# A change to a kernel

A Trainium2 kernel in raw Bass. Each change is traced through the code before it is run; then its result is given, and at the end why.

## The inputs

From the reference program:

~~~python
D_MODEL = 2048
BATCH = 1
SEQ = 256
DEPTH = 2
CHUNK = 64
EPS = 1e-6
NEG = -1e30
CONV_K = 4
HD_A = 128
W_A = D_MODEL // 2
H_A = W_A // HD_A
LOOKBACK = 8
BAND = (LOOKBACK + 1) * CHUNK
REL_MAX = 256
H_B = 4
W_B = D_MODEL // 2
HD_B = W_B // H_B
FORGET_BIAS = 3.0
W_C = D_MODEL // 2
N_BLK_C = 8
BLK_C = W_C // N_BLK_C
C_RG = 8.0
HD_D = 128
W_D = D_MODEL // 2
H_D = W_D // HD_D
EV_SIZES = (W_A, W_A, W_A, W_A, W_B, W_B, W_B, W_B, W_B, 2 * H_B)
OD_SIZES = (W_C, W_C, W_D, W_D, W_D, W_D, H_D, H_D)
EV_IN = sum(EV_SIZES)
OD_IN = sum(OD_SIZES)
W_EV = W_A + W_B
W_OD = W_C + W_D
N_EVEN = (DEPTH + 1) // 2
N_ODD = DEPTH // 2
HEAD_DIM = 128
ROPE_THETA = 10000.0
NORM_EPS = 1e-6
A_HEADS = 8
A_WIDTH = A_HEADS * HEAD_DIM
DIL_CONFIGS = ((128, 1), (512, 4), (2048, 16))
B_HEADS = 4
B_VDIM = 2 * HEAD_DIM
B_WIDTH = B_HEADS * B_VDIM
Q_BLOCK = 128
C_HEADS = D_MODEL // HEAD_DIM
C_WIDTH = C_HEADS * HEAD_DIM
MOBA_BLOCK = 256
MOBA_TOPK = 3
MOBA_Q_CHUNK = 16
def setup_inputs(seed=0):
    out = dict(first_inputs(seed))
    for name, value in second_inputs(seed + 1).items():
        if name != "x":
            out[name + "_2"] = value
    return out
def setup_inputs(seed=0):
    import zlib
    import numpy as np
    out = dict(_drawn_inputs(seed))
    spreads = {}
    factors = {'ev_qn_gain': 8.0,
     'ev_kn_gain': 8.0,
     'ev_rel_bias': 4.407,
     'od_conv_c_b': 3.769,
     'od_gate_b': 5.857,
     'od_onorm': 3.052,
     'norm_ab_2': 5.453,
     'subln_ab_2': 8.0,
     'norm_c_2': 8.0,
     'final_norm_2': 2.839}
    for name, (base, spread) in spreads.items():
        noise = np.random.default_rng([zlib.crc32(name.encode()), seed]).standard_normal(out[name].shape)
        drawn = base * np.exp(spread * noise) if base else spread * noise
        out[name] = jnp.asarray(drawn.astype(out[name].dtype))
    for name, factor in factors.items():
        out[name] = (out[name] * factor).astype(out[name].dtype)
    return out
~~~

## The kernel

This version passes the check below. Parts that the changes do not touch are left out, as marked.

~~~python
from contextlib import ExitStack
import concourse.bass as bass
from concourse import mybir
import numpy as np
from collections import namedtuple
from itertools import accumulate, cycle
F32 = mybir.dt.float32
F32R = mybir.dt.float32r
ALU = mybir.AluOpType
ACT = mybir.ActivationFunctionType
AX = mybir.AxisListType.X
D = 2048
KT = 16
EPS = 1e-6
NEG = -1e30
NRAW = 8
# ... lines 17 to 23 stand in the diff
          "cos": 256, "sin": 256}
VEC = [("n0", 16), ("n1", 16), ("n2", 16), ("n3", 16), ("qg", 1), ("kg", 1), ("cw", 32), ("cb", 8),
       ("dw", 96), ("gb", 16), ("lam", 8), ("eps", 1), ("og", 1),
       ("low16", 32), ("own16", 32), ("eye16", 16)]
ROW = [("ifb", 8), ("alog", 8), ("dtb", 8), ("subln", 256)]
def offsets(parts):
    at, out = 0, {}
    for name, w in parts:
        out[name] = (at, w)
        at += w
    return out, at
COFF, CW = offsets([(n, CWIDTH[n]) for n in CONST])
VOFF, VW = offsets(VEC)
ROFF, RW = offsets(ROW)
def constants():
# ... lines 39 to 45 left out
    def packed(m):
        return np.concatenate([m[:128, :128], m[128:, :]], axis=1).astype(np.float32)
# ... lines 48 to 54 left out
    c["cos"] = np.concatenate([np.cos(ang), np.cos(ang)], axis=1).T
    c["sin"] = np.concatenate([np.sin(ang), -np.sin(ang)], axis=1).T
    return np.ascontiguousarray(np.concatenate([c[n].astype(np.float32) for n in CONST], axis=1))
# ... lines 58 to 134 left out
def program(nc, I, out):
    ctx = ExitStack()
    with ctx:
        def sb(name, cols, dt=F32, where=ctx):
            return where.enter_context(nc.sbuf_tensor(name, [128, cols], dt))
        def sem(name):
            return ctx.enter_context(nc.semaphore(name))
# ... lines 142 to 146 left out
        with ExitStack() as first:
            Y = sb("Y", 2 * D, F32, first)
        SEL, _ = sb("SEL", 768, F32R), sb("Y_REST", 2 * D - 768)
        XHL = sb("XHL", KT * 512, F32R)
        with ExitStack() as first:
            RAW = [sb(f"RAW{i}", 1024, F32, first) for i in range(NRAW)]
        WL = [sb(f"WL{i}", 1024, F32R) for i in range(NRAW)]
        WH = [sb(f"WH{i}", 1024, F32R) for i in range(NHL)]
# ... lines 155 to 157 left out
        S5 = sb("S5", 2048)
        S6 = sb("S6", 2048)
        S0 = sb("S0", 2048)
        with ExitStack() as first:
            S1, S2, S3, S4 = (sb(f"S{i}", 2048, F32, first) for i in range(1, 5))
        YHB, YLB, YHA, YLA = (sb(n, 2048, F32R) for n in ("YHB", "YLB", "YHA", "YLA"))
        ROWZ = sb("ROWZ", 256)
        S = [S0, S1, S2, S3, S4, S5, S6]
        ACC = [ctx.enter_context(nc.psum_tensor(f"ACC{i}", [128, 1024], F32)) for i in range(2)]
        PM = [ctx.enter_context(nc.psum_tensor(f"PM{i}", [128, 512], F32)) for i in range(4)]
# ... lines 168 to 183 left out
        X3, Y3 = two(X[:, :]), two(Y[:, :])
        XHL3 = XHL[:, :].rearrange("p (k c) -> p k c", k=KT)
        XH3, XL3 = XHL3[:, :, 0:256], XHL3[:, :, 256:512]
        YH8 = [x[:, :].rearrange("p (k c) -> p k c", k=8) for x in (YHA, YHB)]
        YL8 = [x[:, :].rearrange("p (k c) -> p k c", k=8) for x in (YLA, YLB)]
        gains = [vec(f"n{i}") for i in range(4)]
# ... lines 190 to 192 left out
        def row_at(layer):
            return ROWR if layer < 2 else S5[:, 1024:1280]
# ... lines 195 to 231 left out
        OFF = S5[:, 0:512].rearrange("p (h c) -> p h c", h=4)
        PT = S5[:, 512:2048].rearrange("p (h c) -> p h c", h=4)
        G = [x[:, 384 * i:384 * i + 384] for x in (XX, TN) for i in range(2)]
        QD, KD, VD, XC, AA, ZD = 0, 1, 2, 3, 4, 6
# ... lines 236 to 255 left out
        def conv_parts(c, i):
            name, b = CONV[c]
            slot, first = {"qd": (QD, 0), "kd": (KD, 8), "vd": (VD, 16), "xc": (XC, 0)}[name]
            for g in range(2):
                n = 4 * b + 2 * i + g
                w = vec("cw", 4 * n, 4 * n + 4) if name == "xc" else vec("dw", 4 * (first + n), 4 * (first + n) + 4)
# ... lines 262 to 304 left out
            return 8 <= a < 16
        def first_of_pair(a):
            return is_diff(a) and a % 2 == 0
        def gated_late(a):
            return 24 <= a < 32
        HO = list(accumulate(2 if is_diff(a) and a % 2 else 1 if gated_late(a) else 0 for a in range(40)))
        YG = list(accumulate(0 if is_diff(a) or gated_late(a) else 1 for a in range(40)))
        RC = list(accumulate(0 if is_diff(a) else 1 for a in range(40)))
        TURN = list(accumulate(0 if g >= 4 and first_of_pair(g - 4) else 1 for g in range(44)))
        def masked(a):
            return 2 * a + 2 if a < 8 else a + 9
        plan = {}
        def values_b(b):
            first = GW if b == 0 else 0
            return slice(VW3 * b + first - GW, VW3 * b + VW3 - GW), slice(first, VW3)
# ... lines 320 to 326 stand in the diff
            put(-1, "warm")
            for b in range(4):
                put(7 + b, "squares", b)
            put(11, "rms_a", 0)
            put(16.5, "rms_b", 0, 1)
        def rounds(steps, items, slot, every):
            for r in range(len(items) + len(steps) - 1):
                for i in reversed(range(len(steps))):
                    if 0 <= r - i < len(items):
                        put(slot + every * r, steps[i], items[r - i], 1)
        def heads_plan(first, slot, every):
            for r in range(11):
                for i, step in ((3, "pv"), (2, "pT"), (1, "scores"), (0, "qkT")):
                    if step == "qkT" and first >= 8:
                        continue
                    h = r - i + (first >= 8)
                    if 0 <= h < 8:
                        late = 1 if first == 24 and step[0] == "p" else 0
                        put(slot + every * r + late, step, first + h + (4 if step[0] == "p" else 0), 1)
                        if step == "scores":
                            put(slot + every * r, "rsum", first + h)
                            put(slot + every * r + 0.5, "normal", first + h)
# ... lines 349 to 449 left out
        def plan2(layer):
# ... lines 451 to 454 left out
            first = 8 + 16 * (layer - 2)
            if layer == 2:
                pairs_plan(L(2, "k0", 3) + 2)
            else:
                heads_plan(first, L(layer, "k0", 3) + 2, 4)
            heads_plan(first + 8, L(layer, "v1", 1) + 2, 4)
# ... lines 461 to 483 left out
        Y_AT, T_AT, FEW_BANK = {}, {}, None
        for slot in sorted(plan):
            for n, (step, item, wants) in enumerate(plan[slot]):
                got = tuple(next(banks) for _ in range(wants))
                plan[slot][n] = (step, item, got[0] if wants == 1 else got)
                if step in ("ty", "yT"):
                    Y_AT[item] = len(Y_AT) + 1
                if step == "ty":
                    T_AT[item] = len(T_AT) + 1
                if step == "few":
                    FEW_BANK = got[0]
        def around(p):
            return ([x for s in (p - 0.5,) for x in plan.get(s, ())], plan.get(p, ()))
        s_vec, s_con, s_warm, s_mask, s_lam, s_tab, s_gw, s_fin, s_out = (
# ... lines 498 to 504 stand in the diff
        s_hi, s_lo, s_mm, s_evA, s_evD = (sem(n) for n in ("s_hi", "s_lo", "s_mm", "s_evA", "s_evD"))
        s_part = sem("s_part")
        s_xt, s_xh, s_xl, s_sq, s_tot, s_root, s_rstd, s_diag, s_bc, s_row = (
            sem(n) for n in ("s_xt", "s_xh", "s_xl", "s_sq", "s_tot", "s_root", "s_rstd", "s_diag", "s_bc", "s_row"))
        s_yt, s_yh, s_yl, s_yg, s_nm, s_zT, s_gz, s_gm = (
            sem(n) for n in ("s_yt", "s_yh", "s_yl", "s_yg", "s_nm", "s_zT", "s_gz", "s_gm"))
        s_qsq, s_bm, s_nq, s_nqr, s_nqG, s_nqD = (sem(n) for n in ("s_qsq", "s_bm", "s_nq", "s_nqr", "s_nqG", "s_nqD"))
        s_gt, s_gd, s_ga, s_mdg, s_mbc, s_msc, s_md, s_ms, s_mo, s_ma = (
            sem(n) for n in ("s_gt", "s_gd", "s_ga", "s_mdg", "s_mbc", "s_msc", "s_md", "s_ms", "s_mo", "s_ma"))
        s_qkT, s_qk, s_sc, s_msk, s_mx, s_rc, s_mix, s_mixA, s_ex, s_pt, s_pts, s_pv, s_ho = (
            sem(n) for n in ("s_qkT", "s_qk", "s_sc", "s_msk", "s_mx", "s_rc", "s_mix", "s_mixA", "s_ex", "s_pt", "s_pts", "s_pv", "s_ho"))
        s_rot, s_dsq, s_sub, s_sln, s_lmd, s_lma, s_gn, s_seed, s_endD, s_endA, s_half = (
            sem(n) for n in ("s_rot", "s_dsq", "s_sub", "s_sln", "s_lmd", "s_lma", "s_gn", "s_seed", "s_endD", "s_endA", "s_half"))
        s_dt, s_dd, s_da, s_cx, s_cw, s_tap, s_silu = (sem(n) for n in ("s_dt", "s_dd", "s_da", "s_cx", "s_cw", "s_tap", "s_silu"))
        s_nsq, s_nt, s_nr, s_na, s_vt, s_vc = (sem(n) for n in ("s_nsq", "s_nt", "s_nr", "s_na", "s_vt", "s_vc"))
        s_one, s_sel, s_dgz, s_dgh, s_dgl, s_dgt, s_mdh, s_mdl, s_mdt, s_zc = (
            sem(n) for n in ("s_one", "s_sel", "s_dgz", "s_dgh", "s_dgl", "s_dgt", "s_mdh", "s_mdl", "s_mdt", "s_zc"))
        s_dg, s_pa, s_pe, s_pk, s_pc, s_pm, s_zero, s_am, s_tri, s_la = (
            sem(n) for n in ("s_dg", "s_pa", "s_pe", "s_pk", "s_pc", "s_pm", "s_zero", "s_am", "s_tri", "s_la"))
        s_neg = sem("s_neg")
        s_lx, s_lc, s_ly, s_ld, s_so, s_sd, s_sa, s_or, s_on, s_gd1 = (
            sem(n) for n in ("s_lx", "s_lc", "s_ly", "s_ld", "s_so", "s_sd", "s_sa", "s_or", "s_on", "s_gd1"))
        s_lg, s_li, s_lxg, s_le, s_lq, s_ls, s_zs, s_zg, s_zh, s_zl = (
            sem(n) for n in ("s_lg", "s_li", "s_lxg", "s_le", "s_lq", "s_ls", "s_zs", "s_zg", "s_zh", "s_zl"))
# ... lines 529 to 539 left out
        def landed(p):
            return s_raw[p % NRAW], 16 * (p // NRAW + 1)
        def split_parts(p):
            j, k0, nk = pieces[p]
            w = jobs[j].n
            src, hi, lo = (x[:, 0:nk * w] for x in (RAW[p % NRAW], WH[p % NHL], WL[p % NRAW]))
            if w < 128:
                both = WH[p % NHL][:, 0:2 * nk * w].rearrange("p (k h c) -> p k h c", k=nk, h=2)
                return src.rearrange("p (k c) -> p k c", k=nk), both[:, :, 0, :], both[:, :, 1, :]
            return src, hi, lo
        def splits_of(p):
            upto = [min(i + (LOOK if i else 1) + 1, NP, i + NHL) for i in range(NP)]
            return range(upto[p - 1] if p else 0, upto[p])
        def acc_of(j):
            if j in FEW:
                return [PM[FEW_BANK][:, :]]
            side = ACC[TURN_OF[j] % 2]
            return [side[:, 0:512], side[:, 512:1024]]
        def halves_of(j):
# ... lines 559 to 564 stand in the diff
        o3 = out.rearrange("(t p) c -> p t c", p=128)
        n_cos, n_dil = COFF["cos"][0], COFF["dilated"][0]
        block = ctx.enter_context(nc.Block())
        @block.sync
        def sync(e):
            def load_x(q):
                e.dma_start(X3[:, :, 512 * q:512 * q + 512], x_rows[:, :, 512 * q:512 * q + 512]).then_inc(s_x[q], 16)
            def load(p):
                j, k0, nk = pieces[p]
                dst = RAW[p % NRAW][:, 0:nk * jobs[j].n]
                if nk == 16:
                    src = I["few1"]
                elif jobs[j].n == VW3:
# ... lines 578 to 608 stand in the diff
                    e.wait_ge(s_evD, at_D(2, "k1", 3))
                    e.dma_start(C[:, n_cos:n_dil], I["const"][:, n_cos:n_dil]).then_inc(s_tab, 16)
                load(p)
                if p in (8, 10, 12, 14):
                    load_x((p - 8) // 2)
                if p == 16:
                    e.dma_start(C[:, 0:n_dil], I["const"][:, 0:n_dil]).then_inc(s_con, 16)
                if p == 18:
                    e.dma_start(RB[:, :], I["row"].partition_broadcast(128)).then_inc(s_con, 16)
            for t in range(2):
                for q in (1, 2, 3):
                    c = slice(512 * q, 512 * q + 512)
                    e.wait_ge(s_endD, 3 * t + q)
                    e.dma_start(o3[:, t, c], Y3[:, t, c]).then_inc(s_out, 16)
            e.wait_ge(s_out, 128)
        @block.tensor
        def tensor(e):
# ... lines 626 to 630 left out
            def products(p):
# ... lines 632 to 634 left out
                hi = WH[p % NHL][:, 0:nk * w].rearrange("p (k n) -> p k n", k=nk)
                lo = WL[p % NRAW][:, 0:nk * w].rearrange("p (k n) -> p k n", k=nk)
                first_k, last_k = (J.order[0] * 4, J.order[-1] * 4 + 3) if J.order else (0, 15)
                if p >= EARLY:
# ... lines 639 to 647 left out
                for kk in range(nk):
# ... lines 649 to 657 left out
                    else:
                        xh, xl = XH3[:, kt, :], XL3[:, kt, :]
                        pairs = XHL3[:, kt, :].rearrange("p (h t c) -> p h c t", h=2, t=2)
                        if j == J_OF[J.layer, {0: "va", 1: "qds"}.get(J.layer, "v0"), 0]:
                            e.wait_ge(s_xl, 16 * J.layer + kt + 1)
# ... lines 663 to 666 left out
                    elif p < EARLY:
                        e.wait_ge((s_hi0, s_hi)[kk], p + 1)
                        for t in range(2):
                            e.matmul(acc[t], xh[:, 128 * t:128 * t + 128], in_turn(hi[:, kk, :]), start=f, stop=False)
                            e.matmul(acc[t], xl[:, 128 * t:128 * t + 128], in_turn(hi[:, kk, :]), start=False, stop=False)
                        e.wait_ge((s_lo0, s_lo)[kk], p + 1)
                        for t in range(2):
                            m = e.matmul(acc[t], xh[:, 128 * t:128 * t + 128], in_turn(lo[:, kk, :]), start=False, stop=l)
                    elif J.mode == "tok":
                        wh, wl = in_turn(hi[:, kk, :]), in_turn(lo[:, kk, :])
# ... lines 677 to 682 left out
                    elif J.mode == "wide":
                        (wh0, wh1), (wl0, wl1) = ((w[:, kk, 0:128], w[:, kk, 128:256]) for w in (hi, lo))
# ... lines 685 to 688 left out
                    else:
                        for g in range(w // 128):
                            o = acc[g // 2][:, 256 * (g % 2):256 * (g % 2) + 256]
                            wh, wl = hi[:, kk, 128 * g:128 * g + 128], lo[:, kk, 128 * g:128 * g + 128]
# ... lines 693 to 696 left out
            def last_products():
                assert all(step not in steps for p in range(NP - TAIL, NP) for x in around(p) for step, _, _ in x)
                for t in range(2):
                    for p in range(NP - TAIL, NP):
                        j, k0, nk = pieces[p]
                        hi, lo = (x[:, :].rearrange("p (k n) -> p k n", k=nk) for x in (WH[p % NHL], WL[p % NRAW]))
                        o = acc_of(j)[t]
                        if t == 0:
                            e.wait_ge(s_lo, p + 1)
                        for kk in range(nk):
                            kt = k0 + kk
                            th, tl = (x[kt // 8][:, kt % 8, 128 * t:128 * t + 128] for x in (YH8, YL8))
                            wh, wl = in_turn(hi[:, kk, :]), in_turn(lo[:, kk, :])
                            e.matmul(o, th, wh, start=False, stop=False, skip_group_check=True)
                            e.matmul(o, th, wl, start=False, stop=False, skip_group_check=True)
                            m = e.matmul(o, tl, wh, start=False, stop=p == NP - 1 and kk == nk - 1, skip_group_check=True)
                        if t:
                            m.then_inc(s_mm)
                    if t == 0:
                        m.then_inc(s_half)
# ... lines 717 to 723 stand in the diff
                o = bank(b)
                for kk in range(2):
                    for t in range(2):
                        m = e.transpose(o[:, 256 * kk + 128 * t:256 * kk + 128 * t + 128],
                                        X3[:, t, 256 * q + 128 * kk:256 * q + 128 * kk + 128], ident)
                m.then_inc(s_xt)
                read_out[b] = (s_xl, 16 * layer + 2 * q + 2)
            def rms_b(layer, b):
                e.wait_ge(s_diag, layer + 1)
                e.matmul(bank(b)[:, 0:256], ones, row_at(layer), start=True, stop=True).then_inc(s_bc)
                read_out[b] = (s_row, layer + 1)
            def turn_rows(o, at, w, fold):
                for t in range(2):
                    m = e.matmul(o[:, w * t:w * t + w], at[:, 128 * t:128 * t + 128], fold, start=True, stop=True)
                return m
# ... lines 739 to 790 left out
            def pT(g, b):
                if g < 4:
                    e.wait_ge(s_ms, 5 * g + 2)
                    src = qk_slot(g)
                else:
# ... lines 796 to 799 left out
                    src = sc_slot(g)
                o = bank(b)
                for c, _, _ in BLK:
                    m = e.transpose(o[:, c:c + 128], src[:, c:c + 128], ident)
# ... lines 804 to 917 left out
            def level_x(item, bs):
# ... lines 919 to 922 left out
                for u in range(2):
# ... lines 924 to 926 left out
                    for i in range(4):
                        for lo, hi in spots(level):
                            m = e.matmul(blocks(o, hi, 0, lo)[:, i, :], blocks(AT, lo, u, hi)[:, i, :], blocks(TN, lo, u, lo)[:, i, :],
# ... lines 930 to 932 left out
            def level_y(item, bs):
                half, level = item
                for u in range(2):
# ... lines 936 to 938 left out
                    for i in range(4):
                        for lo, hi in spots(level):
                            m = e.matmul(blocks(o, lo, 0, hi)[:, i, :], blocks(XX, hi, u, lo)[:, i, :], blocks(TT, hi, u, hi)[:, i, :],
                                         start=True, stop=True, skip_group_check=True)
                            if level < 6:
                                m = e.matmul(blocks(o2, hi, 0, lo)[:, i, :], blocks(TT, hi, u, hi)[:, i, :], blocks(XX, hi, u, lo)[:, i, :],
# ... lines 945 to 990 left out
                    if step in steps:
                        steps[step](item, b)
            go(plan[-1])
            for p in range(NP - TAIL):
                before, after = around(p)
                go(before)
                products(p)
                go(after)
            last_products()
        @block.scalar
        def scalar(e):
            e.dma_start(VC[:, 0:16], I["vec"][:, 0:16]).then_inc(s_vec0, 16)
            def split(p):
                src, hi, lo = split_parts(p)
                if p < EARLY:
# ... lines 1006 to 1017 stand in the diff
                e.activation(hi, src, ACT.Copy).then_inc(s_hi)
            def evacuate(j, p):
                J, acc = jobs[j], acc_of(j)
                c = slice(512 * J.b, 512 * J.b + 512)
                if J.kind == "copy":
                    o, c = values_b(J.b) if J.name == "vb" else (c, slice(0, 512))
                    dst = tok({"vb": 2, "va": 5, "v0": 2, "v1": 5}[J.name])[:, 0, o]
                    e.wait_ge(s_mm, p + 1)
                    e.wait_ge(s_rstd, J.layer + 1)
                    if J.name == "vb" and J.b == 0:
                        e.wait_ge(s_gd, 1)
                    e.activation(dst, acc[0][:, c], ACT.Copy, scale=rstd[:, 0:1]).then_inc(s_evA)
                elif J.kind == "qk":
                    s, sums = (3, ssA[0]) if J.name == "qa" else (4, ssA[1])
                    for t in range(2):
# ... lines 1033 to 1040 left out
                elif J.kind == "gate":
# ... lines 1042 to 1045 left out
                    for t in range(2):
                        if i:
                            e.wait_ge(s_gm, 2 * (i - 1) + t + 1)
                        e.activation(gate_ring(J.layer, t), acc[t], ACT.Sigmoid if J.name == "ob" else ACT.Silu,
                                     scale=rstd[:, t:t + 1]).then_inc(s_evA)
                elif J.kind == "conv":
# ... lines 1052 to 1055 left out
                    for i in range(2):
                        e.activation(tiles(conv_ring(k, i)), by_token(acc[i]), ACT.Copy).then_inc(s_evA)
                elif J.kind == "zd":
# ... lines 1059 to 1061 left out
                    for t in range(2):
                        e.activation(tok(ZD)[:, t, c], acc[t], ACT.Silu, scale=rstd[:, t:t + 1]).then_inc(s_evA)
                elif J.kind == "add":
                    for t in range(2):
                        e.wait_ge(s_evD, D_AT[j] - 1 + t)
                        if t:
                            e.wait_ge(s_sq, 8 * (J.layer + 1) + 2 * J.b + 1)
                        e.activation(SC[:, c], X3[:, t, c], ACT.Square,
                                     accum_out=ssq[:, 4 * t + J.b:4 * t + J.b + 1]).then_inc(s_sq)
            def warm(_, b):
                e.wait_ge(s_warm, 1)
                e.activation(unused, S5[:, 1024:1025], ACT.Copy)
            def seed(_, b):
                e.wait_ge(s_evD, at_D(3, "out", 1))
                for t in range(2):
                    e.activation(acc_of(len(jobs) - 1)[t], X3[:, t, 1536:2048], ACT.Copy).then_inc(s_seed)
# ... lines 1078 to 1087 stand in the diff
                for kk in range(2):
                    n = 2 * q + kk
                    e.activation(XH3[:, n, :], PM[b][:, 256 * kk:256 * kk + 256], ACT.Copy, scale=gains[layer][:, n:n + 1]).then_inc(s_xh)
            def squares(b, _):
                c = slice(512 * b, 512 * b + 512)
                e.wait_ge(s_x[b], 16)
                for t in range(2):
                    if t:
                        e.wait_ge(s_sq, 2 * b + 1)
                    e.activation(SC[:, c], X3[:, t, c], ACT.Square, accum_out=ssq[:, 4 * t + b:4 * t + b + 1]).then_inc(s_sq)
            def root(_, b):
                e.activation(unused, vec("eps"), ACT.Sqrt)
            def rms_a(layer, _):
                e.wait_ge(s_tot, layer + 1)
                e.activation(rstd, tot, ACT.Sqrt, bias=vec("eps"), scale=1.0 / D).then_inc(s_root)
            def gates1(_, b):
                e.wait_ge(s_gd, 4)
                e.activation(tmp8, tmp8, ACT.Exp, scale=-1.0).then_inc(s_ga)
                e.wait_ge(s_ga, 1)
                e.activation(tmp8, tmp8, ACT.Ln, bias=1.0).then_inc(s_ga)
            def selectors(layer, _):
# ... lines 1109 to 1111 left out
                e.activation(SEL[:, 0:512], C[:, 0:512], ACT.Copy, scale=0.0).then_inc(s_sel)
                e.wait_ge(s_sel, layer + 1)
                for j in range(4):
                    d = e.activation(SEL[QUAD[j], 128 * j:128 * j + 128], ones[QUAD[j], :], ACT.Copy)
                d.then_inc(s_one)
            def decay_cols(_, b):
                e.wait_ge(s_gd, 8)
                e.wait_ge(s_dgz, 1)
                e.activation(columns(S6)[:, :, :, 0].bitcast(F32R), av, ACT.Copy).then_inc(s_mdh)
            def decay_rows(_, b):
                e.wait_ge(s_mdt, 1)
                e.activation(SEL[:, 512:768], PM[b][:, 0:256], ACT.Copy).then_inc(s_mdg)
            def cols_of(half):
                return totl[:, :, 4 * half:4 * half + 4]
            def columns_step(half, _):
                e.wait_ge(s_dd, 9)
                e.wait_ge(s_zc, half + 1)
                e.activation(columns(TT)[:, :, :, 0].bitcast(F32R), cols_of(half), ACT.Copy).then_inc(s_dgh)
            def rows(half, b):
                e.wait_ge(s_dgt, half + 1)
                e.activation(SEL[:, 512:768], PM[b][:, 0:256], ACT.Copy).then_inc(s_dg)
# ... lines 1133 to 1139 left out
            def pT(g, b):
                e.wait_ge(s_pt, TURN[g])
                e.activation(pt_slot(g), PM[b][:, 0:384], ACT.Copy).then_inc(s_pts)
            def norm_qk(_, b):
                for j in range(2):
                    e.wait_ge(s_qsq, 16 * j + 16)
                    e.activation(ssA[j], ssA[j], ACT.Sqrt, bias=vec("eps"), scale=1.0 / 128).then_inc(s_nq)
            def qkT(a, b):
# ... lines 1148 to 1150 left out
                e.activation(qk[:, 0:256], PM[b][:, 0:256], ACT.Copy, scale=qks).then_inc(s_qk)
                e.activation(qk[:, 256:512], PM[b][:, 256:512], ACT.Copy).then_inc(s_qk)
# ... lines 1153 to 1158 left out
            def normal(a, _):
                sc, den = sc_slot(a + 4), cols(a + 4)[:, 2:4]
                e.wait_ge(s_rc, RC[a])
                e.activation(sc[:, 0:128], sc[:, 0:128], ACT.Copy, scale=den[:, 0:1]).then_inc(s_nm)
                e.activation(sc[:, 128:384], sc[:, 128:384], ACT.Copy, scale=den[:, 1:2]).then_inc(s_nm)
# ... lines 1164 to 1166 left out
            def yT(item, _):
# ... lines 1168 to 1172 left out
                e.activation(YH8[q // 4][:, 2 * (q % 4):2 * (q % 4) + 2, :], y_pair(q).rearrange("p (k c) -> p k c", k=2),
                             ACT.Copy).then_inc(s_yh)
            def mix1(i, _):
                p1, r1 = sc_slot(12 + 2 * i), cols(12 + 2 * i)[:, 2:4]
                e.wait_ge(s_mix, 5 * i + 1)
                e.activation(p1[:, 0:128], p1[:, 0:128], ACT.Copy, scale=r1[:, 0:1]).then_inc(s_mixA)
                e.activation(p1[:, 128:384], p1[:, 128:384], ACT.Copy, scale=r1[:, 1:2]).then_inc(s_mixA)
            def pv(g, b):
# ... lines 1181 to 1185 left out
                if is_diff(a):
                    i = h // 2
                    for t in range(2):
                        y = Y3[:, t, 1024 + 256 * i:1280 + 256 * i]
                        e.activation(y, PM[b][:, 256 * t:256 * t + 256], ACT.Copy).then_inc(s_ho)
# ... lines 1191 to 1197 left out
                e.activation(y_of(a), PM[b][:, 0:256], ACT.Copy).then_inc(s_ho)
            def ty(item, b):
# ... lines 1200 to 1203 left out
                if item[0] == 1:
                    e.activation(YH8[q // 4][:, n:n + 2, :], turned, ACT.Copy, scale=vec("og")).then_inc(s_yh)
                else:
                    e.activation(YH8[q // 4][:, n:n + 2, :], turned, ACT.Copy).then_inc(s_yh)
            def copied(item, _):
                c, i = item
                e.wait_ge(s_cx, 2 * c + i + 1)
                for n, dst, w, src in conv_parts(c, i):
                    if c < 6:
                        e.activation(dst, src, ACT.Copy, scale=w[:, 3:4]).then_inc(s_cw)
                    else:
                        e.activation(dst, src, ACT.Identity, scale=w[:, 3:4], bias=vec("cb", n, n + 1)).then_inc(s_cw)
            def silu(item, _):
                c, i = item
                for g, (n, dst, w, src) in enumerate(conv_parts(c, i)):
                    e.wait_ge(s_tap, 12 * c + 6 * i + 5 + g)
                    e.activation(dst, dst, ACT.Silu).then_inc(s_silu)
            def decays1(_, b):
                e.wait_ge(s_dt, 1)
                e.wait_ge(s_rstd, 2)
                for t in range(2):
                    e.activation(beta[:, t, :], PM[b][:, 16 * t + 8:16 * t + 16], ACT.Sigmoid, scale=rstd[:, t:t + 1]).then_inc(s_da)
            def decays2(_, b):
                e.wait_ge(s_dd, 3)
                e.activation(tmp, absx, ACT.Exp, scale=-1.0).then_inc(s_da)
                e.activation(lt, row("alog"), ACT.Exp).then_inc(s_da)
                e.wait_ge(s_dd, 4)
                e.activation(lu, lu, ACT.Exp, scale=-1.0).then_inc(s_da)
# ... lines 1232 to 1251 left out
            def turn_v(h, b):
                e.wait_ge(s_vt, h + 1)
                e.wait_ge(s_na, 4 * (h // 4) + 4)
                for t in range(2):
                    e.activation(feat(VD)[:, h, 128 * t:128 * t + 128], PM[b][:, 128 * t:128 * t + 128], ACT.Copy,
                                 scale=kn[:, t, h:h + 1]).then_inc(s_vc)
# ... lines 1258 to 1263 left out
            def tri(item, _):
                half, part = item
                if part == 0:
                    e.wait_ge(s_pm, 20 * half + 20)
                    for c in QUAD:
                        e.activation(A32T[c], eights(AT)[c, :, c], ACT.Copy).then_inc(s_la)
                if part == 1:
                    e.wait_ge(s_zero, 3 * half + 3)
                    for c in QUAD:
                        upper, right = slice(c.start, c.start + 16), slice(c.start + 16, c.stop)
                        e.activation(AM(half)[upper, :, 16:32], eights(AT)[upper, :, right], ACT.Copy).then_inc(s_am)
            def small_x(half, b):
                e.wait_ge(s_lx, lxy_at(half, 4, 1))
                e.activation(X32, eights(PM[b][:, 0:256]), ACT.Copy).then_inc(s_lc)
            def spread_t(half, _):
                e.wait_ge(s_ld, 5 * half + 1)
                e.wait_ge(s_zero, 3 * half + 2)
                for c in QUAD:
                    e.activation(eights(TN)[c, :, c], A32T[c], ACT.Copy).then_inc(s_la)
            def level_x(item, bs):
                half, level = item
                for u in range(2):
                    e.wait_ge(s_lx, lxy_at(half, level, u))
                    for lo, hi in spots(level):
                        e.activation(blocks(XX, hi, u, lo), blocks(PM[bs[u]], hi, 0, lo), ACT.Copy).then_inc(s_lc)
            def level_y(item, bs):
                half, level = item
                for u in range(2):
                    e.wait_ge(s_ly, lxy_at(half, level, u))
                    for lo, hi in spots(level):
                        e.activation(blocks(TT, lo, u, hi), blocks(PM[bs[2 * u]], lo, 0, hi), ACT.Copy, scale=-1.0).then_inc(s_neg)
                    if level < 6:
                        for lo, hi in spots(level):
                            e.activation(blocks(TN, hi, u, lo), blocks(PM[bs[2 * u + 1]], hi, 0, lo), ACT.Copy, scale=-1.0).then_inc(s_neg)
# ... lines 1298 to 1303 left out
            def onorm(half, _):
                hs = slice(4 * half, 4 * half + 4)
                e.wait_ge(s_sa, 8 * half + 8)
                e.activation(oss[:, :, hs], oss[:, :, hs], ACT.Sqrt, bias=vec("eps"), scale=1.0 / 128).then_inc(s_or)
# ... lines 1308 to 1311 left out
            def decay_lru(n, _):
# ... lines 1313 to 1315 left out
                e.activation(feat(AA)[:, n, :], yc(n), ACT.Exp, scale=nsp8[:, n:n + 1]).then_inc(s_le)
                e.wait_ge(s_le, 2 * n + 1)
                e.activation(yc(n), yc(n), ACT.Tanh, scale=sp4[:, n:n + 1]).then_inc(s_le)
# ... lines 1319 to 1326 left out
            def split_c(item, _):
# ... lines 1328 to 1330 left out
                e.activation(YHA[:, 256 * n:256 * n + 512], Y3[:, b, 512 * i:512 * i + 512], ACT.Copy).then_inc(s_zh)
# ... lines 1332 to 1334 left out
            def subln(part, _):
                if part == 0:
                    e.wait_ge(s_dsq, 8)
                    e.activation(ss, ss, ACT.Sqrt, bias=vec("eps"), scale=1.0 / 256).then_inc(s_sln)
# ... lines 1339 to 1361 left out
            for t in range(2):
# ... lines 1363 to 1371 left out
                e.activation(rstd[:, t:t + 1], ssq[:, 4 * t + 3:4 * t + 4], ACT.Sqrt, bias=part[:, t:t + 1], scale=1.0 / D).then_inc(s_root)
                e.wait_ge(s_rstd, 5 + t)
                e.wait_ge(s_gn, t + 1)
                e.activation(Y3[:, t, 0:512], Y3[:, t, 0:512], ACT.Copy, scale=rstd[:, t:t + 1]).then_inc(s_endA)
                e.wait_ge(s_endA, t + 1)
                e.dma_start(o3[:, t, 0:512], Y3[:, t, 0:512]).then_inc(s_out, 16)
        @block.vector
        def vector(e):
            def split(p):
                src, hi, lo = split_parts(p)
                if p < EARLY:
                    c = slice(0, 512)
                    if p == 0:
                        x0(0)
                    e.wait_ge(s_hi0, p + 1)
                    e.tensor_tensor(lo[:, c], src[:, c], hi[:, c].bitcast(F32), ALU.subtract).then_inc(s_lo0)
# ... lines 1388 to 1394 stand in the diff
                J, acc = jobs[j], acc_of(j)
                c = slice(512 * J.b, 512 * J.b + 512)
                if J.kind == "feat":
                    f = two(S[0 if J.name == "qb" else 1][:, 512 * J.b:512 * J.b + 512])
                    e.wait_ge(s_mm, p + 1)
                    e.tensor_reduce(f.rearrange("p g (t c) -> p g t c", t=2), halves_of(j), AX, ALU.add).then_inc(s_evD)
                    e.wait_ge(s_row, 1)
                    e.wait_ge(s_evD, D_AT[j] - 1)
                    e.tensor_tensor(f, f, row2, ALU.mult).then_inc(s_evD)
                elif J.kind == "zT":
                    z, r = two(z_of(j)), rowz2 if J.layer else row2
                    e.wait_ge(s_mm, p + 1)
                    if J.name == "zg":
                        e.wait_ge(s_rot, len(ROPE))
                        e.wait_ge(s_gm, 2 * len(GATE))
# ... lines 1410 to 1420 left out
                elif J.kind == "copy":
                    o, c = values_b(J.b) if J.name == "vb" else (c, slice(0, 512))
                    dst = tok({"vb": 2, "va": 5, "v0": 2, "v1": 5}[J.name])[:, 1, o]
# ... lines 1424 to 1428 left out
                    e.tensor_scalar(dst, acc[1][:, c], rstd[:, 1:2], None, ALU.mult).then_inc(s_evD)
                elif J.kind == "qk":
                    dst = tok(3 if J.name == "qa" else 4)
                    e.wait_ge(s_mm, p + 1)
                    for t in range(2):
                        e.tensor_scalar(dst[:, t, c], acc[t], rstd[:, t:t + 1], None, ALU.mult).then_inc(s_evD)
# ... lines 1435 to 1451 left out
                elif J.kind == "rope":
                    r = ROPE.index(j)
                    s = int(J.name[1]) * 3 + (J.name[0] == "k")
                    cos, sin = (con(x).unsqueeze(1).broadcast_to([128, 2, 256]) for x in ("cos", "sin"))
                    lo, hi = slice(0, 64), slice(64, 128)
                    dst, t2 = feat(s)[:, 2 * J.b:2 * J.b + 2, :], two(S6[:, 512 * (r % 2):512 * (r % 2) + 512])
                    e.wait_ge(s_mm, p + 1)
                    e.tensor_reduce(dst.rearrange("p g (t c) -> p g t c", t=2), halves_of(j), AX, ALU.add).then_inc(s_evD)
                    e.wait_ge(s_row, J.layer + 1)
                    if r > 1:
                        e.wait_ge(s_rot, r - 1)
                    e.wait_ge(s_evD, D_AT[j] - 3)
                    for x, y in ((lo, hi), (hi, lo)):
                        e.tensor_tensor(t2[x], dst[y], sin[y], ALU.mult).then_inc(s_evD)
                    e.wait_ge(s_evD, D_AT[j] - 1)
                    e.tensor_tensor(dst, dst, cos, ALU.mult).then_inc(s_evD)
            def warm(_, b):
# ... lines 1469 to 1475 stand in the diff
                e.wait_ge(s_xh, 16 * layer + 2 * q + 2)
                for kk in range(2):
                    n = 2 * q + kk
                    e.scalar_tensor_tensor(XL3[:, n, :], PM[b][:, 256 * kk:256 * kk + 256], gains[layer][:, n:n + 1],
                                           XH3[:, n, :].bitcast(F32), ALU.mult, ALU.subtract).then_inc(s_xl)
            def rms_a(layer, _):
                e.wait_ge(s_sq, 8 * layer + 8)
                e.tensor_reduce(tot, ssq.rearrange("p (t q) -> p t q", t=2), AX, ALU.add).then_inc(s_tot)
                e.wait_ge(s_root, layer + 1)
                e.reciprocal(rstd, rstd).then_inc(s_rstd)
                if layer == 0:
                    e.wait_ge(s_con, 32)
                if layer < 4:
                    at = row_at(layer)
                    e.wait_ge(s_rstd, layer + 1)
# ... lines 1491 to 1621 left out
            def yT(item, _):
                q = item[1]
                hi = YH8[q // 4][:, 2 * (q % 4):2 * (q % 4) + 2, :].bitcast(F32)
                e.wait_ge(s_yh, Y_AT[item])
                e.tensor_tensor(YL8[q // 4][:, 2 * (q % 4):2 * (q % 4) + 2, :], y_pair(q).rearrange("p (k c) -> p k c", k=2), hi,
                                ALU.subtract).then_inc(s_yl)
            def ty(item, b):
# ... lines 1629 to 1631 left out
                turned, hi = PM[b][:, :].rearrange("p (k c) -> p k c", k=2), YH8[q // 4][:, n:n + 2, :].bitcast(F32)
                if item[0] == 1:
                    e.scalar_tensor_tensor(YL8[q // 4][:, n:n + 2, :], turned, vec("og"), hi, ALU.mult, ALU.subtract).then_inc(s_yl)
                else:
                    e.tensor_tensor(YL8[q // 4][:, n:n + 2, :], turned, hi, ALU.subtract).then_inc(s_yl)
            def taps(item, _):
# ... lines 1638 to 1640 left out
                for j in (2, 1, 0):
                    s = 3 - j
                    for g, (n, dst, w, src) in enumerate(conv_parts(c, i)):
                        if j < 2:
                            e.wait_ge(s_tap, done - 1)
                        e.scalar_tensor_tensor(dst[:, s:256], src[:, 0:256 - s], w[:, j:j + 1], dst[:, s:256],
# ... lines 1647 to 1808 left out
            def lambdas(_, b):
                lam = S5[:, 0:512]
                e.wait_ge(s_lam, 16)
                for j in range(2):
                    e.tensor_tensor_reduce(S5[:, 512 + 128 * j:640 + 128 * j], lam[:, 256 * j:256 * j + 128],
# ... lines 1814 to 1871 left out
        def gpsimd(e):
            def evacuate(j, p):
# ... lines 1874 to 1898 left out
                elif J.kind == "rope":
                    s, r = int(J.name[1]) * 3 + (J.name[0] == "k"), ROPE.index(j)
                    dst = feat(s)[:, 2 * J.b:2 * J.b + 2, :]
                    e.wait_ge(s_evD, D_AT[j])
                    e.tensor_tensor(dst, dst, two(S6[:, 512 * (r % 2):512 * (r % 2) + 512]), ALU.add).then_inc(s_rot)
            def load_bias(h):
                b = bias_ring(h)
                e.dma_start(b, I["bias"][h]).then_inc(s_bias[h % 2], 16)
# ... lines 1907 to 1939 left out
            def gate_w(_, b):
                e.wait_ge(s_tap, 96)
                e.dma_start(feat(AA), I["od_gate_w"].rearrange("n p c -> p n c")).then_inc(s_gw, 16)
# ... lines 1943 to 1952 left out
            def load_mask(_, b):
                e.wait_ge(s_mm, F(2, "v0", 0) + 1)
                e.dma_start(con("dilated"), I["const"][:, n_dil:n_dil + 384]).then_inc(s_mask, 16)
                e.dma_start(S5[:, 0:512], I["lam_ab_2"].partition_broadcast(128)).then_inc(s_lam, 16)
            def load_gain(_, b):
                e.wait_ge(*finished(39))
                e.dma_start(S0[:, :], I["final_norm_2"].partition_broadcast(128)).then_inc(s_fin, 16)
# ... lines 1960 to 1978 left out
def arrange(a):
    import numpy as _np
# ... lines 1981 to 1984 left out
    for j, k0, nk in piece_list(jobs):
        J = jobs[j]
        w = a[J.w][0][128 * k0:128 * (k0 + nk)]
        if J.n == VW3:
            w = _np.concatenate([w[:, 9216:9216 + GW], w[:, 6144:7168]], axis=1)
            x = w[:, VW3 * J.b:VW3 * J.b + VW3]
        else:
            x = w[:, J.c0:J.c0 + J.n]
        if J.mode == "tok" and J.n >= 128:
            x = x.reshape(-1, J.n // 2, 2).transpose(0, 2, 1).reshape(-1, J.n)
        x = _np.ascontiguousarray(x.reshape(nk, 128, J.n).transpose(1, 0, 2).reshape(128, nk * J.n))
        if nk == 16:
            m["few1"] = x
        else:
            (values if J.n == VW3 else packed).append(x)
# ... lines 2000 to 2005 stand in the diff
        "n0": col(a["ev_norm"][0]), "n1": col(a["od_norm"][0]), "n2": col(a["norm_ab_2"][0]), "n3": col(a["norm_c_2"][0]),
        "qg": col(a["ev_qn_gain"][0]), "kg": col(a["ev_kn_gain"][0]),
        "cw": a["od_conv_c_w"][0].reshape(4, 8, 128).transpose(2, 1, 0).reshape(128, 32),
        "cb": col(a["od_conv_c_b"][0]),
        "dw": a["od_conv_d_w"][0].reshape(4, 24, 128).transpose(2, 1, 0).reshape(128, 96),
        "gb": col(a["od_gate_b"][0]), "lam": col(a["od_lambda"][0]),
        "og": col(a["od_onorm"][0]),
        "eps": _np.full((128, 1), EPS, _np.float32),
        "low16": (own & (c % 16 < t % 16)).astype(_np.float32), "own16": own.astype(_np.float32),
        "eye16": (c[:, :16] == t % 16).astype(_np.float32),
    }
    m["vec"] = _np.ascontiguousarray(_np.concatenate([parts[n] for n, _ in VEC], axis=1))
    rows = {"ifb": a["ev_if_bias"][0], "alog": a["od_a_log"][0], "dtb": a["od_dt_bias"][0],
            "subln": a["subln_ab_2"][0]}
    m["row"] = _np.ascontiguousarray(_np.concatenate([rows[n] for n, _ in ROW]))
    m["bias"] = _np.ascontiguousarray(a["ev_rel_bias"][0][:, 384 + t - _np.arange(256)[None, :]])
    m["od_gate_w"] = _np.ascontiguousarray(a["od_gate_w"][0])
    m["lam_ab_2"] = _np.ascontiguousarray(a["lam_ab_2"][0].reshape(512))
    m["final_norm_2"] = _np.ascontiguousarray(a["final_norm_2"])
    m["const"] = constants()
    return m
def kernel(**inputs):
    import numpy as _np
# ... lines 2029 to 2031 left out
    m = arrange({k: _np.asarray(v) for k, v in inputs.items()})
# ... lines 2033 to 2041 left out
~~~

## The check

Each version is built for the chip and then run in the instruction-level simulator with its race detector on. The run must end, and the outputs must be finite and agree with the reference within bounds. A version can fail by a data race, a semaphore race, a deadlock, NaN or inf, wrong values, a read of memory that it has not written, or a refusal by the build. The simulator fills memory that was never written with NaN and refuses most reads of bytes that still belong to an earlier tile.

## Change 1, to the kernel above

~~~diff
--- before.py
+++ after.py
@@ -17,7 +17,7 @@
 NHL = 6
 LOOK = 5
 TAIL = 4
-WARM = 3
+WARM = 4
 EARLY = 3
 CONST = ["ident", "ones", "triu", "masku", "causal", "cos", "sin", "dilated"]
 CWIDTH = {"ident": 128, "ones": 128, "triu": 128, "masku": 128, "causal": 384, "dilated": 384,
@@ -320,7 +320,7 @@
         def put(slot, step, item=0, wants=0):
             plan.setdefault(slot, []).append((step, item, wants))
         banks = cycle((0, 1, 2, 3))
-        X_PARTS = ((0, 1), (1, 1), (2, 2), (4, 2), (6, 2), (8, 4), (12, 4))
+        X_PARTS = ((2, 2), (4, 4), (8, 4), (12, 4))
         def part_of_x(i):
             return slice(256 * X_PARTS[i][0], 256 * sum(X_PARTS[i]))
         def begin_plan():
@@ -498,7 +498,7 @@
             sem(n) for n in ("s_vec", "s_con", "s_warm", "s_mask", "s_lam", "s_tab", "s_gw", "s_fin", "s_out"))
         s_x = [sem(f"s_x{i}") for i in range(4)]
         s_xT = [sem(f"s_xT{i}") for i in range(len(X_PARTS))]
-        s_raw0 = [sem(f"s_raw0_{i}") for i in range(EARLY)]
+        s_first = sem("s_first")
         s_hi0, s_lo0, s_vec0 = sem("s_hi0"), sem("s_lo0"), sem("s_vec0")
         s_raw = [sem(f"s_raw{i}") for i in range(NRAW)]
         s_bias = [sem(f"s_bias{i}") for i in range(2)]
@@ -559,6 +559,8 @@
             return ACC[TURN_OF[j] % 2][:, :].rearrange("p (g h c t) -> p g t c h", g=2, h=2, t=2)
         def by_token(x):
             return x.rearrange("p (g c t) -> p g t c", c=128, t=2)
+        def raw_x(n):
+            return RAW[0][:, 512 + 256 * n:768 + 256 * n] if n < 2 else Y[:, 256 * n:256 * n + 256]
         def tiles(x):
             return x.rearrange("p (g t c) -> p g t c", c=128, t=2)
         x_rows = I["x"].rearrange("(t p) c -> p t c", p=128)
@@ -578,31 +580,27 @@
                     src = I["wv"][p - F(0, "vb", 0)]
                 else:
                     src = I["w"][p - sum(q < p and (pieces[q][2] == 16 or jobs[pieces[q][0]].n == VW3) for q in range(NP))]
-                if p < EARLY:
-                    e.dma_start(dst[:, 0:512], src[:, 0:512]).then_inc(s_raw0[p], 16)
-                    if p == 0:
-                        load_xT(1)
-                    dst, src = dst[:, 512:1024], src[:, 512:1024]
+                if p == 0:
+                    e.dma_start(dst, I["first"]).then_inc(s_first, 16)
+                    dst, src = Y[:, 0:512], src[:, 512:1024]
                 if p >= NRAW:
                     e.wait_ge(s_mm, p - NRAW + 1)
                 e.dma_start(dst, src).then_inc(s_raw[p % NRAW], 16)
             def load_xT(i):
                 e.dma_start(Y[:, part_of_x(i)], I["xT"][:, part_of_x(i)]).then_inc(s_xT[i], 16)
-            load_xT(0)
             load(0)
             load(1)
-            load_xT(2)
+            load_xT(0)
             load(2)
             load(3)
-            load_xT(3)
+            load_xT(1)
             load(4)
             load(5)
-            load_xT(4)
+            load_xT(2)
+            load(6)
             e.dma_start(VC[:, 16:VW], I["vec"][:, 16:VW]).then_inc(s_vec, 16)
-            load(6)
             load(7)
-            load_xT(5)
-            load_xT(6)
+            load_xT(3)
             again = F(2, "zs", 0) + NRAW
             for p in range(NRAW, NP):
                 if p == again:
@@ -717,7 +715,7 @@
             def warm(_, b):
                 e.wait_ge(s_warm, 1)
                 for _ in range(WARM):
-                    e.matmul(PM[0][:, :], S5[:, 1024:1152], S5[:, 1024:1536], start=True, stop=True)
+                    e.matmul(PM[0][:, 0:256], S5[:, 1024:1152], S5[:, 1024:1280], start=True, stop=True)
             def xt(i, b):
                 layer, q = divmod(i, 8)
                 e.wait_ge(s_evD, at_D(layer - 1, "out", q // 2))
@@ -1006,12 +1004,15 @@
                     c = slice(0, 512)
                     if p == 0:
                         x0(0)
-                    e.wait_ge(s_raw0[p], 16)
+                    if p == 0:
+                        e.wait_ge(s_first, 16)
+                    else:
+                        e.wait_ge(*landed(p))
                     e.activation(hi[:, c], src[:, c], ACT.Copy).then_inc(s_hi0)
                     if p == 0:
                         x0(1)
                     c = slice(512, 1024)
-                    src, hi = src[:, c], hi[:, c]
+                    src, hi = src[:, c] if p else Y[:, 0:512], hi[:, c]
                 e.wait_ge(*landed(p))
                 if p >= NHL:
                     e.wait_ge(s_mm, p - NHL + 1)
@@ -1078,10 +1079,12 @@
             def x0(n):
                 if n in (0, 8):
                     e.wait_ge(s_vec if n else s_vec0, 16)
+                if n == 0:
+                    e.wait_ge(s_first, 16)
                 for i, (k, _) in enumerate(X_PARTS):
                     if k == n:
                         e.wait_ge(s_xT[i], 16)
-                e.activation(XH3[:, n, :], Y[:, 256 * n:256 * n + 256], ACT.Copy, scale=gains[0][:, n:n + 1]).then_inc(s_xh)
+                e.activation(XH3[:, n, :], raw_x(n), ACT.Copy, scale=gains[0][:, n:n + 1]).then_inc(s_xh)
             def xt(i, b):
                 layer, q = divmod(i, 8)
                 e.wait_ge(s_xt, i - 7)
@@ -1388,7 +1391,9 @@
                     if p == 0:
                         x0(1)
                     c = slice(512, 1024)
-                    src, hi, lo = src[:, c], hi[:, c], lo[:, c]
+                    src, hi, lo = src[:, c] if p else Y[:, 0:512], hi[:, c], lo[:, c]
+                    if p == 0:
+                        e.wait_ge(s_xl, 2)
                 e.wait_ge(s_hi, p + 1)
                 e.tensor_tensor(lo, src, hi.bitcast(F32), ALU.subtract).then_inc(s_lo)
             def evacuate(j, p):
@@ -1469,7 +1474,7 @@
                 e.memset(S5[:, 1024:1536], 0.0).then_inc(s_warm)
             def x0(n):
                 e.wait_ge(s_xh, n + 1)
-                e.scalar_tensor_tensor(XL3[:, n, :], Y[:, 256 * n:256 * n + 256], gains[0][:, n:n + 1],
+                e.scalar_tensor_tensor(XL3[:, n, :], raw_x(n), gains[0][:, n:n + 1],
                                        XH3[:, n, :].bitcast(F32), ALU.mult, ALU.subtract).then_inc(s_xl)
             def xt(i, b):
                 layer, q = divmod(i, 8)
@@ -2000,6 +2005,7 @@
     m["w"], m["wv"] = _np.stack(packed), _np.stack(values)
     m["x"] = _np.ascontiguousarray(a["x"][0])
     m["xT"] = _np.ascontiguousarray(a["x"][0].T.reshape(16, 128, 256).transpose(1, 0, 2).reshape(128, 4096))
+    m["first"] = _np.ascontiguousarray(_np.concatenate([m["w"][0][:, 0:512], m["xT"][:, 0:512]], axis=1))
     t, c = _np.arange(128)[:, None], _np.arange(32)[None, :]
     own = t % 32 // 16 == c // 16
     parts = {
~~~

### Trace

1. The hunks, in order.
 - `WARM` goes from 3 to 4.
 - `X_PARTS` becomes four parts that start at tile 2.
 - `s_raw0` (three semaphores) goes and `s_first` comes. `s_xT` shrinks from 7 to 4.
 - `raw_x(n)` is new. It gives RAW[0] columns 512:1024 for n = 0, 1 and Y otherwise.
 - `load`: piece 0 arrives as `I["first"]` into RAW[0], and its second half goes into Y[:, 0:512]. Pieces 1 and 2 become one DMA each. The issue order of the xT parts, `vec` and load(6) changes.
 - PE `warm`: 256 columns instead of 512.
 - Scalar `split` and `x0`: new waits, and new sources for p = 0.
 - Vector `split`: a Y source and a wait on `s_xl`. Vector `x0`: `raw_x`.
 - `arrange`: `m["first"]`.

2. Warm matmuls. `e.memset(S5[:, 1024:1536], 0.0).then_inc(s_warm)` covers both operands, 1024:1152 and 1024:1280. The output is PM[0][:, 0:256], inside one 2 KiB bank, with `start=True`. Could someone read PM[0] columns 256:512 and expect zeros? The printed users of a PM bank, such as `xt`, `rms_b` and `pT`, write their columns before the copy reads them, so nothing printed depends on the old zeros.

3. Coverage of xT. `part_of_x` gives (2,2) → 512:1024, (4,4) → 1024:2048, (8,4) → 2048:3072, (12,4) → 3072:4096. Tiles 0 and 1 come from `first`. The calls are load_xT(0), (1), (2), (3), one per semaphore. Scalar `x0(n)` waits at n = 2, 4, 8 and 12. Tile 3 or 15 needs no wait of its own, because the earlier wait on the same queue covers the whole part. Vector `x0` follows through `s_xh`, n + 1.

4. Contents of `first`. `m["w"][0][:, 0:512]` beside `m["xT"][:, 0:512]` is [128, 1024]. The xT layout is tile-major, 256 columns a tile, so RAW[0] 512:768 is tile 0 and 768:1024 is tile 1, as `raw_x` has it. Is piece 0 really `w[0]`? For p = 0 the sum in `load` runs over no q, so the packed branch gives index 0. The EARLY code uses two 512-column halves, hence nk = 2 and n = 512. A few or vb piece does not fit that: nk = 16 is the few case, and `wv` pieces have width VW3. How `kernel` declares the entries of m is left out.

5. Piece 0 loading. `dst` is RAW[0][:, 0:1024] for `first`. Then `dst, src = Y[:, 0:512], src[:, 512:1024]` is issued with `s_raw[0]` += 16. Shapes are 512 to 512. Y[:, 0:512] is disjoint from load_xT(0), which begins at 512. Pieces 1 and 2 fill all of RAW[1] and RAW[2] on `s_raw[1]` and `s_raw[2]`. `landed(1)` is value 16, and both halves are in that DMA. The wait before `hi0` is now the same as before `hi`, which is later but sound.

6. Scalar for p = 0. x0(0) waits on `s_vec0` and `s_first` 16, reads RAW[0] 512:768 and brings `s_xh` to 1. The first half gives `hi0`. x0(1) reads 768:1024 and brings `s_xh` to 2. Then `src` becomes Y[:, 0:512], the wait is `landed(0)`, `s_raw[0]` ≥ 16, and `s_hi` goes to 1. The conditional binds only the first member of the tuple, so `hi[:, c]` stays. DMA completion is waited at the full 16 each time, which the Trainium skill requires for all data to have landed.

7. Aliasing. `RAW` is taken inside `with ExitStack() as first:`, which closes before `WL` is allocated with the same eight 1024-column, 4-byte tensors. So WL[0] can lie on RAW[0]. Then vector's second `lo` of piece 0 writes RAW[0] 512:1024, just where tiles 0 and 1 of xT sit. Is that write after every read?
 - Scalar reads: x0(0) and x0(1) bring `s_xh` to 2, and vector `x0(1)` waits for `s_xh` ≥ 2.
 - Vector reads: x0(0) and x0(1) increment `s_xl`. The new `e.wait_ge(s_xl, 2)` stands before the `lo` subtraction. The Trainium skill treats same-engine dependencies as needing a semaphore, and this is one.
 
 The first-half `lo` touches only 0:512, which is in place over its own source and after `s_hi0` ≥ 1. The xT columns are left alone until the wait has passed.

8. Does that vector wait deadlock? Vector issues x0(0), lo0, x0(1), then waits for 2. x0(0) and x0(1) need `s_xh` 1 and 2. Scalar gives them without waiting on vector, from `s_vec0`, `s_first` and `s_hi0` alone. Both `s_xl` increments precede the wait on the queue, so it is met.

9. Vector's read of Y[:, 0:512] comes after `e.wait_ge(s_hi, p + 1)`, and `s_hi` 1 follows scalar's `s_raw[0]` wait. Written data is thus read. For p = 1 and 2 the source stays RAW, ordered through `s_hi0` and `s_hi`.

10. Reuse of RAW[0]. Piece 8 waits `s_mm` ≥ 1. Product 0 waits `s_hi0`, `s_lo0`, `s_hi` and `s_lo`, each ≥ 1, and `s_lo` 1 stands behind `s_xl` 2. So all readers and the in-place writes are done before the new DMA. `s_raw[0]` then goes from 16 to 32, with no two DMAs on it in flight together.

11. Reuse of Y[:, 0:512]. It lies under SEL. `selectors` copies `C[:, 0:512]`, which is loaded at p == 16, after the sync queue has waited `s_mm` ≥ 9. That is past piece 0's split. The waits of `selectors` itself are left out. Other Y writers, such as `pv`, come after the projections they use, so after product 0.

12. Order of early DMAs. load(0) to load(7) have no waits, since p < NRAW. Moving `vec` past load(6) only delays `s_vec`, which x0(8) waits for. No cycle forms. The semaphore count drops by five.

13. Weighing. The riskiest new access is the second `lo` of piece 0, which overwrites the xT columns sharing RAW[0]. It is closed by `e.wait_ge(s_xl, 2)` on vector together with `s_xh` ≥ 2. The weight half in Y is closed by `landed(0)`, then `s_hi`. No fault was found in the printed lines, and the values computed are the same. The forecast is that the version passes.

Verdict before the run: it passes the check (chance of passing: 90 in 100).

### Result

The version passed the check. It also gave the right result on a Trainium2 chip.

## Why change 1 passed

A near version failed with a data race:

~~~text
RaceCondition: Single-core race (core 0)
WRITE(WL0) without proper synchronization with prior op READ(RAW0) which is DVE instruction #2, but this WRITE is only synchronized with DVE instructions through #1.
Prior Instruction I-16354 : DVE TensorScalarPtr wait:S[s_xh]>=1 out=[dt.float32r@XHL_set+256:[[8192, 128], [1, 256]]] in=[dt.float32@RAW0_set+512:[[1024, 128], [1, 256]], dt.float32@VC_set:[[308, 128], [1, 1]], dt.float32@XHL_set:[[8192, 128], [1, 256]]] op0=AluOpType.mult reverse0=False op1=AluOpType.subtract reverse1=False apply_transpose=False is_tensor_scalar_addr=False is_scalar_tensor_tensor=True is_tensor_tensor_scan=False negate_second_output=False  update:S[s_xl]++1
[cut]
~~~

From that version to this one:

~~~diff
--- before.py
+++ after.py
@@ -1393,4 +1393,6 @@
                     c = slice(512, 1024)
                     src, hi, lo = src[:, c] if p else Y[:, 0:512], hi[:, c], lo[:, c]
+                    if p == 0:
+                        e.wait_ge(s_xl, 2)
                 e.wait_ge(s_hi, p + 1)
                 e.tensor_tensor(lo, src, hi.bitcast(F32), ALU.subtract).then_inc(s_lo)
~~~

The place where it could most easily have broken is RAW[0]. `raw_x` puts tiles 0 and 1 of the transposed input in columns 512:1024. `RAW` is taken inside a closed `ExitStack` before `WL` is allocated, and the message shows WL0 in conflict with RAW0. The first `lo` of piece 0 covers only 0:512, the weights it reads itself. The second covers 512:1024, where vector's `x0(0)` and `x0(1)` read.

The line that keeps it right is `e.wait_ge(s_xl, 2)` under `if p == 0`. Those two reads are the first two increments of `s_xl`, and they are issued before the wait, so it is met and orders both reads. Scalar's reads are covered through `s_xh`.

The near version lacks exactly that line. Its message names a READ(RAW0) at +512 by DVE instruction #2, which writes XHL at +256 after `S[s_xh]>=1`: vector's `x0(0)`. Its instruction is not printed, but the first `lo` does not reach column 512 and stands before the added wait, which cured the race; the second `lo` is the first write to WL0 after it. The write was ordered only through DVE #1. The deciding rule comes from the message: program order on the vector queue does not order a write after an earlier read. The near version on a chip: not run.

The trace in hindsight. The forecast was right. Step 7 decided it: it found WL[0] over RAW[0] and the wait that closes it. Its rule is cited too widely: "The Trainium skill treats same-engine dependencies as needing a semaphore". The skill page states this for read-after-write; this is write-after-read, and the rule is the message's. Step 8 is false at "from `s_vec0`, `s_first` and `s_hi0` alone": scalar's `x0(0)` waits on `s_vec0` and `s_first`, `x0(1)` has no wait of its own, and scalar itself increments `s_hi0`. Its "without waiting on vector" also leaves out scalar's `warm`, in plan slot -1, which waits on `s_warm` from vector's memset. No cycle follows, since that memset waits on nothing in scalar's `x0`. Step 7's "can lie" is settled by the WL0 and RAW0 conflict in the message. Steps 4 and 11 rested partly on left-out lines; the pass settles the doubts there for the simulator.

To carry over. When input data is parked in the spare half of a staging buffer whose bytes alias an output, look for an explicit wait between the last read of the parked data and the write over it, even when both are on the vector engine.
